# A change to a kernel

A Trainium2 kernel in Tile. Each change is traced through the code before it is run; then its result is given, and at the end why.

## The inputs

From the reference program:

~~~python
D_MODEL = 1024
BATCH = 1
SEQ = 256
DEPTH = 2
ATT_HEADS = 8
ATT_HEAD_DIM = 64
ATT_WIDTH = ATT_HEADS * ATT_HEAD_DIM
MOBA_BLOCK = 256
MOBA_TOPK = 3
MOBA_Q_CHUNK = 32
RET_HEADS = 4
RET_HEAD_DIM = 128
RET_WIDTH = RET_HEADS * RET_HEAD_DIM
RET_CHUNK = 128
ROPE_BASE = 10000.0
IN_PROJ_WIDTH = 3 * ATT_WIDTH + 4 * RET_WIDTH
D_FF = 2816
N_EXPERTS = 8
TOP_K = 2
EXPERT_D_FF = 2816
MOE_GROUP = 128
EPS = 1e-6
kernel_name = "hymba_moba_retnet_moe_adaln"
_drawn_inputs = setup_inputs
def setup_inputs(seed: int = 0) -> dict:
    key = jax.random.key(seed)
    ks = jax.random.split(key, 20)
    n_dense = (DEPTH + 1) // 2
    n_moe = DEPTH // 2
    D = D_MODEL
    def nrm(k, shape, scale):
        return jax.random.normal(k, shape, jnp.float32) * scale
    return {
        "x": nrm(ks[0], (BATCH, SEQ, D), 1.0),
        "c": nrm(ks[1], (BATCH, D), 1.0),
        "norm_mix_g": 1.0 + nrm(ks[2], (DEPTH, D), 0.05),
        "norm_ffn_g": 1.0 + nrm(ks[3], (DEPTH, D), 0.05),
        "ada_w": nrm(ks[4], (DEPTH, D, 6 * D), 0.5 * D ** -0.5),
        "ada_b": nrm(ks[5], (DEPTH, 6 * D), 0.02),
        "w_in": nrm(ks[6], (DEPTH, D, IN_PROJ_WIDTH), D ** -0.5),
        "w_out": nrm(ks[7], (DEPTH, ATT_WIDTH + RET_WIDTH, D), (ATT_WIDTH + RET_WIDTH) ** -0.5),
        "att_out_g": 1.0 + nrm(ks[8], (DEPTH, ATT_WIDTH), 0.05),
        "ret_out_g": 1.0 + nrm(ks[9], (DEPTH, RET_WIDTH), 0.05),
        "ffn_w_gate": nrm(ks[10], (n_dense, D, D_FF), D ** -0.5),
        "ffn_w_up": nrm(ks[11], (n_dense, D, D_FF), D ** -0.5),
        "ffn_w_down": nrm(ks[12], (n_dense, D_FF, D), D_FF ** -0.5),
        "router_w": nrm(ks[13], (n_moe, D, N_EXPERTS), D ** -0.5),
        "moe_w_gate": nrm(ks[14], (n_moe, N_EXPERTS, D, EXPERT_D_FF), D ** -0.5),
        "moe_w_up": nrm(ks[15], (n_moe, N_EXPERTS, D, EXPERT_D_FF), D ** -0.5),
        "moe_w_down": nrm(ks[16], (n_moe, N_EXPERTS, EXPERT_D_FF, D), EXPERT_D_FF ** -0.5),
        "final_norm_g": 1.0 + nrm(ks[17], (D,), 0.05),
    }
def setup_inputs(seed=0):
    import zlib
    import numpy as np
    out = dict(_drawn_inputs(seed))
    spreads = {}
    factors = {'ret_out_g': 3.415, 'att_out_g': 3.289, 'norm_ffn_g': 3.251}
    for name, (base, spread) in spreads.items():
        noise = np.random.default_rng([zlib.crc32(name.encode()), seed]).standard_normal(out[name].shape)
        drawn = base * np.exp(spread * noise) if base else spread * noise
        out[name] = __import__('jax').numpy.asarray(drawn.astype(out[name].dtype))
    for name, factor in factors.items():
        out[name] = (out[name] * factor).astype(out[name].dtype)
    return out
~~~

## The kernel

This version passes the check below. Parts that the changes do not touch are left out, as marked.

~~~python
import math
from contextlib import ExitStack
import numpy as np
import concourse.bass as bass
import concourse.tile as tile
from concourse import mybir
from concourse._compat import with_exitstack
F32 = mybir.dt.float32
F32R = mybir.dt.float32r
BF = mybir.dt.bfloat16
I32 = mybir.dt.int32
U32 = mybir.dt.uint32
AF = mybir.ActivationFunctionType
OP = mybir.AluOpType
AX = mybir.AxisListType
D = 1024
KD = 8
NF = 11
NE = 8
EPS = 1e-6
RAW_BUFS = 5
SH1, SC1, G1, SH2, SC2, G2 = range(6)
IN_COLS = {"q_a": 0, "k_a": 512, "v_a": 1024, "q_r": 1536, "k_r": 2048, "v_r": 2560, "g_r": 3072}
IN_ORDER = ("v_a", "v_r", "q_a", "k_a", "q_r", "k_r", "g_r")
def _interleave(pe, ada):
    out, j = [], 0
    for i, u in enumerate(pe):
        out.append(u)
        while j < len(ada) and (j + 1) * len(pe) <= (i + 1) * len(ada):
            out.append(ada[j])
            j += 1
    return out + ada[j:]
def unit_list():
    def ada(l, *vs):
        return [("ada", l, v, u) for v in vs for u in range(4)]
    def w_in(l, order=IN_ORDER):
        us = []
        for n in order:
            kind = "qk" if n in ("q_a", "k_a") else "in"
            us += [(kind, l, IN_COLS[n], h) for h in range(2)]
        return us
    def swiglu(e):
        us = [("gu", e, 0, 0), ("gu", e, 0, 1)]
        for c in range(NF):
            if c + 1 < NF:
                us += [("gu", e, c + 1, 0), ("gu", e, c + 1, 1)]
            us.append(("dn", e, c, 0))
        return us
    def w_out(l):
        return [("out", l, p, n) for p in range(2) for n in range(2)]
    us = []
    for j in range(4):
        us += [("ada0", 0, 0, j), ("ada0", 0, 1, j), ("vq", 0, 0, j)]
        if j % 2:
            us.append(("in", 0, IN_COLS["k_a"], j // 2))
    us += _interleave(w_in(0, ("v_r", "q_r", "k_r", "g_r")), ada(0, G1, SH2))
    a, wo = ada(0, SC2), w_out(0)
    us += wo[:1] + a[:2] + wo[1:2] + a[2:] + wo[2:]
    us += _interleave(swiglu(-1), ada(0, G2) + ada(1, SH1, SC1, G1, SH2, SC2))
    us += _interleave(w_in(1), ada(1, G2)) + w_out(1)
    for e in range(NE):
        us += swiglu(e)
    return us
UNITS = unit_list()
N_MAIN = len(UNITS)
C_C, C_NMG, C_NFG, C_AG, C_RG, C_RW, C_AB = 0, 8, 24, 40, 48, 56, 120
N_COLS = 216
K_ID, K_COS, K_SIN, K_DM, K_TRI, K_IOTA, K_I8, K_FOLD = 0, 128, 384, 640, 1664, 1792, 1920, 1928
N_K = K_FOLD + 64
# ... lines 70 to 81 left out
):
    nc = tc.nc
    V, S, PE, PL = nc.vector, nc.scalar, nc.tensor, nc.gpsimd
    cst = ctx.enter_context(tc.tile_pool(name="cst", bufs=1))
    sb = ctx.enter_context(tc.tile_pool(name="sb", bufs=1))
    pp = ctx.enter_context(tc.tile_pool(name="pp", bufs=1, space=bass.MemoryType.PSUM))
    ctx.enter_context(tc.manual_schedule())
    def big(tag, shape, dt=F32, bufs=1):
        return sb.tile(shape, dt, tag=tag, name=tag, bufs=bufs)
    def small(n, tag, bufs=2, dt=F32):
        return sb.tile([128, n], dt, tag=tag, name=tag, bufs=bufs)
    class Ring:
        def __init__(self, tiles):
            self.tiles, self.i = tiles, 0
        def __call__(self):
            t = self.tiles[self.i % len(self.tiles)]
            self.i += 1
            return t
    def pool_bank():
        return pp.tile([128, 512], F32, tag="mm", name="mm", bufs=4)
    src = {"mm": pool_bank}
    def bank(tag="mm"):
        if tag == "mm":
            return src["mm"]()
        return pp.tile([128, 512], F32, tag=tag, name=tag, bufs=1)
    raws = [cst.tile([128, 2048], F32, name=f"raw{i}") for i in range(RAW_BUFS)]
    his = [cst.tile([128, 2048], F32R, name=f"hi{i}") for i in range(3)]
    los = [cst.tile([128, 2048], F32R, name=f"lo{i}") for i in range(3)]
    acc_t, acc_done = {}, []
    class Stream:
        dma = split = part = ready = used = held = 0
        def copy(self):
            o = Stream()
            o.__dict__.update(self.__dict__)
            return o
        def load(self):
            if self.dma < N_MAIN:
                nc.sync.dma_start(raws[self.dma % RAW_BUFS], w[self.dma])
                self.dma += 1
        def can_step(self):
            if self.split >= N_MAIN:
                return False
            return UNITS[self.split][0].startswith("ada") or self.ready < self.used + 3 - self.held
        def step(self):
            u = UNITS[self.split]
            t = raws[self.split % RAW_BUFS]
            p = self.part
            last = 1
            if u[0] == "ada":
                _, l, v, q = u
                if q == 0 and p == 0:
                    acc_t[l, v] = big("acc", [128, D], F32, 2)
                    if v in (G1, G2):
                        gates[l, v] = big("gate", [128, D], F32, 2)
                        nc.scalar.dma_start(gates[l, v], bass.AP(tensor=ada_b.tensor,
                                                                 offset=ada_b.offset + (6 * l + v) * D,
                                                                 ap=[[0, 128], [1, D]]))
                mul_acc(acc_t[l, v], t[:, p * D:(p + 1) * D], 2 * q + p)
                if q == 3 and p == 1:
                    acc_done.append((l, v, self.used + 2))
            elif u[0] == "ada0":
                _, _, h, j = u
                mul_acc(acc_t[j], t[:, p * 512:(p + 1) * 512], 4 * h + p)
                last = 3
            else:
                c = slice(p * D, (p + 1) * D)
                hi, lo = his[self.ready % 3][:, c], los[self.ready % 3][:, c]
                S.activation(hi, t[:, c], AF.Copy)
                V.tensor_tensor(lo, t[:, c], hi.bitcast(F32), OP.subtract)
                self.ready += p
            self.part += 1
            if p == last:
                self.part = 0
                self.split += 1
                self.load()
        def get(self, n=1):
            self.held = 0
            while self.ready < self.used + n:
                self.step()
            us = [(his[(self.used + i) % 3], los[(self.used + i) % 3]) for i in range(n)]
            self.used += n
            self.held = n
            return us
    cur = {"st": Stream()}
    def get(n=1):
        us = cur["st"].get(n)
        return us if n > 1 else us[0]
    def pump(n=1, free=0):
        st = cur["st"]
        st.held -= free
        if n and st.ready <= st.used and st.held < 2:
            n += 1
        for _ in range(n):
            if st.can_step():
                st.step()
    def mul_acc(a, wt, k):
        if k == 0:
            V.tensor_scalar(a, wt, csilu[:, 0:1], None, op0=OP.mult)
        else:
            V.scalar_tensor_tensor(a, wt, csilu[:, k:k + 1], a, op0=OP.mult, op1=OP.add)
    xs = cst.tile([128, 2, D], F32)
    ct = cst.tile([128, N_COLS], F32)
    kt = cst.tile([128, N_K], F32)
    kbt = cst.tile([128, 256], BF)
    S.dma_start(ct, cols)
    S.dma_start(kt[:, 0:128], kf[:, 0:128])
    xr = x.rearrange("(t p) d -> p t d", p=128)
    for t in range(2):
        nc.sync.dma_start(xs[:, t], xr[:, t])
    for _ in range(RAW_BUFS):
        cur["st"].load()
    ident = kt[:, K_ID:K_ID + 128]
    cosb = kt[:, K_COS:K_COS + 256].rearrange("p (t c) -> p t c", t=2)
    sinb = kt[:, K_SIN:K_SIN + 256].rearrange("p (t c) -> p t c", t=2)
    dmask = kt[:, K_DM:K_DM + 1024].rearrange("p (h c) -> p h c", h=4)
    tri = kt[:, K_TRI:K_TRI + 128]
    iota = kt[:, K_IOTA:K_IOTA + 128]
    iota8 = kt[:, K_I8:K_I8 + 8]
    fold = kt[:, K_FOLD:K_FOLD + 64]
    identb = kbt[:, 0:128]
    cmask = kbt[:, 128:256]
    ones = cst.tile([128, 128], F32)
    PL.memset(ones, 1.0)
    mhalf = cst.tile([128, 8], F32)
    PL.memset(mhalf, -0.5)
    for p in range(2):
        a = big("acc", [128, D], F32, 2)
        for q in range(2):
            acc_t[2 * p + q] = a[:, 512 * q:512 * q + 512]
    csilu = cst.tile([128, 8], F32)
    S.activation(csilu, ct[:, C_C:C_C + 8], AF.Silu)
    gates = {}
    ab = {(l, i): cst.tile([128, 16], F32, name=f"ab{l}{i}") for l in range(2) for i in range(2)}
    def bias_cols(l, v, ps, k0, k1):
        t = ab[l, 0 if v < 3 else 1]
        b0 = C_AB + 48 * l + 8 * v
        bias = ct[:, b0 + k0:b0 + k1]
        if v in (SH1, SH2):
            V.tensor_tensor(t[:, 8 + k0:8 + k1], ps, bias, OP.add)
        else:
            g0 = (C_NMG if v == SC1 else C_NFG) + 8 * l
            V.scalar_tensor_tensor(t[:, k0:k1], ps, 1.0, bias, op0=OP.add, op1=OP.add)
            V.tensor_tensor(t[:, k0:k1], t[:, k0:k1], ct[:, g0 + k0:g0 + k1], OP.mult)
    def red_cols(l, v, tag="mm"):
        a = acc_t[l, v]
        ps = bank(tag)
        for k in range(KD):
            PE.matmul(ps[:, k:k + 1], a[:, k * 128:(k + 1) * 128], ones[:, 0:1], start=True, stop=True)
        bias_cols(l, v, ps[:, 0:8], 0, 8)
    def red_gate(l, v, tag="mm"):
        a, g = acc_t[l, v], gates[l, v]
        for n in range(2):
            c = slice(n * 512, (n + 1) * 512)
            ps = bank(tag)
            PE.matmul(ps, ones, a[:, c], start=True, stop=True)
            V.tensor_tensor(g[:, c], ps, g[:, c], OP.add)
    def flush_acc(now=False, tag="mm"):
        while acc_done and (now or acc_done[0][2] <= cur["st"].used):
            l, v, _ = acc_done.pop(0)
            (red_gate if v in (G1, G2) else red_cols)(l, v, tag)
            if (l, v) == (1, SC2):
                router_prep()
    def rstd(ss, n, width):
        v = small(8, "rv", 4)
        r = small(8, "rr", 4)
        V.tensor_scalar(v[:, :n], ss[:, :n], 1.0 / width, EPS, op0=OP.mult, op1=OP.add)
        PL.tensor_tensor(r[:, :n], v[:, :n], mhalf[:, :n], op=OP.pow)
        return r
    def x_rstd(t):
        ss = small(3, "ss", 4)
        for n in range(2):
            j = big("wp", [128, 512], F32, 4)
            S.activation(j, xs[:, t, n * 512:(n + 1) * 512], AF.Square, accum_out=ss[:, n:n + 1])
        V.tensor_tensor(ss[:, 2:3], ss[:, 0:1], ss[:, 1:2], OP.add)
        return rstd(ss[:, 2:3], 1, D)
    def x_scale(t, r, eng=None):
        xn = []
        for b in range(2):
            xb = big("wf", [128, 512], F32, 3)
            src_x = xs[:, t, b * 512:(b + 1) * 512]
            if eng is S:
                S.activation(xb, src_x, AF.Copy, scale=r[:, 0:1])
            else:
                V.tensor_scalar(xb, src_x, r[:, 0:1], None, op0=OP.mult)
            xn.append(xb)
        return xn
    def x_transpose(t, xn):
        bs = []
        for b in range(2):
            ps = bank(("da", "db", "dc", "dd")[2 * t + b])
            for k in range(4):
                PE.transpose(ps[:, k * 128:(k + 1) * 128], xn[b][:, k * 128:(k + 1) * 128], ident)
            bs.append(ps)
        return bs
    def split_store(hf, hi, lo):
        V.tensor_copy(hi, hf)
        V.tensor_tensor(lo, hf, hi.bitcast(F32), OP.subtract)
    def norm_affine(bs, t, key, hh, hl):
        a = ab[key]
        for b in range(2):
            hf = big("wp", [128, 4, 128], F32, 4)
            for k in range(4):
                kk = 4 * b + k
                S.activation(hf[:, k, :], bs[b][:, k * 128:(k + 1) * 128], AF.Identity,
                             bias=a[:, 8 + kk:9 + kk], scale=a[:, kk:kk + 1])
            sl = (slice(None), slice(4 * b, 4 * b + 4), slice(t * 128, (t + 1) * 128))
            split_store(hf, hh[sl], hl[sl])
    def mm3(ps, xh, xl, wh, wl, first, last):
        PE.matmul(ps, xh, wh, start=first, stop=False)
        PE.matmul(ps, xh, wl, start=False, stop=False)
        PE.matmul(ps, xl, wh, start=False, stop=last)
    def cut(u, k):
        return u[0].rearrange("p (k n) -> p k n", k=k), u[1].rearrange("p (k n) -> p k n", k=k)
    fills = []
    def tick(n=1):
        if fills:
            f = fills.pop(0)
            if f is not None:
                f()
        pump(n)
    def hT_pair(tag_h="H", tag_l="L"):
        return big(tag_h, [128, 8, 256], F32R), big(tag_l, [128, 8, 256], F32R)
    def residual(t, n, ps, g):
        c = slice(n * 512, (n + 1) * 512)
        tmp = big("wp", [128, 512], F32, 4)
        V.tensor_tensor(tmp, ps, g[:, c], OP.mult)
        V.tensor_tensor(xs[:, t, c], xs[:, t, c], tmp, OP.add)
    def mixer(l, hh, hl, begin, after):
        def tok(t, k):
            return hh[:, k, t * 128:(t + 1) * 128], hl[:, k, t * 128:(t + 1) * 128]
        def tok_unit(ps, u, half, t):
            wh, wl = cut(u, 4)
            for kk in range(4):
                k = 4 * half + kk
                xh, xl = tok(t, k)
                mm3(ps[t], xh, xl, wh[:, kk], wl[:, kk], k == 0, k == 7)
                if kk % 2:
                    tick()
        def tok_chunk(ps=None, halves=(0, 1)):
            ps = ps or [bank(), bank()]
            for half in halves:
                u = get()
                for t in range(2):
                    tok_unit(ps, u, half, t)
                flush_acc()
            return ps
        def tr_evac(dst, m0, ps, scale):
            S.activation(dst[:, m0:m0 + 2, :], ps.rearrange("p (m n) -> p m n", m=2), AF.Copy, scale=scale)
        def tr_mm(o, wh, wl, c, k, kk, skip=False):
            PE.matmul(o, wh[:, kk, c], hh[:, k, :], start=k == 0 and not skip, stop=False, skip_group_check=True)
            PE.matmul(o, wl[:, kk, c], hh[:, k, :], start=False, stop=False, skip_group_check=True)
            PE.matmul(o, wh[:, kk, c], hl[:, k, :], start=False, stop=k == 7, skip_group_check=True)
        def tr_chunk(dst, scale):
            for half in range(2):
# ... lines 336 to 343 left out
                tr_evac(dst, 2 * half, ps, scale)
                flush_acc()
        u1 = big("U1", [128, 2, 2, 512])
        va, oa = u1[:, 0], u1[:, 1]
        u0 = big("U0", [128, 2, 4, 256])
        qT, kT = u0[:, 0], u0[:, 1]
        def put(dst, ps, func=AF.Copy):
            for t in range(2):
                S.activation(dst[:, t], ps[t], func)
        if l == 0:
            pv = [bank("da"), bank("db")]
            pq = [bank("dc"), bank("dd")]
            pk = [bank(), bank()]
            for j in range(4):
                u = begin(j)
                wh, wl = cut(u, 2)
                for part in range(3):
                    wp = (wh, wl, wh)[part]
                    for kk in range(2):
                        k = 2 * j + kk
                        for t in range(2):
                            PE.matmul(pv[t], tok(t, k)[part // 2], wp[:, kk, 0:512],
                                      start=k == 0 and part == 0, stop=k == 7 and part == 2)
                for m in range(4):
                    for kk in range(2):
# ... lines 369 to 371 left out
                if j % 2 == 0:
                    mid0(j)
                else:
                    u = get()
                    wh, wl = cut(u, 4)
                    for m in range(4):
                        for kk in range(4):
                            k = 2 * (j - 1) + kk
                            tr_mm(pk[m // 2][:, (m % 2) * 256:(m % 2) * 256 + 256], wh, wl,
                                  slice(m * 128, (m + 1) * 128), k, kk, skip=m % 2 == 1)
                        if m == 1 and kk == 3:
                            mid0(j)
            put(va, pv)
# ... lines 385 to 420 left out
        def att_t(h):
            ps = bank(("dc", "dd")[h % 2])
            p = Pt.pop(h)
            for b in range(3):
                PE.transpose(ps[:, b * 128:(b + 1) * 128], p[:, b * 128:(b + 1) * 128], ident)
            pT = big("fh", [128, 384], F32, 2)
            S.activation(pT, ps[:, 0:384], AF.Copy)
            TPt[h] = (ps, pT)
        def att_pv(h):
            ps, pT = TPt.pop(h)
            vs = slice(h * 64, (h + 1) * 64)
            PE.matmul(ps[:, 384:448], pT[:, 0:128], va[:, 0, vs], start=True, stop=True)
            PE.matmul(ps[:, 448:512], pT[:, 128:256], va[:, 0, vs], start=True, stop=False)
            PE.matmul(ps[:, 448:512], pT[:, 256:384], va[:, 1, vs], start=False, stop=True)
            V.reciprocal(rs[:, h:h + 9:8], sums[:, h:h + 9:8])
            for t in range(2):
                i = 8 * t + h
                S.activation(oa[:, t, vs], ps[:, 384 + 64 * t:448 + 64 * t], AF.Copy, scale=rs[:, i:i + 1])
        def att_step(i):
            def f():
                if i < 8:
                    att_s(i)
                if 0 <= i - 2 < 8:
                    att_t(i - 2)
                if 0 <= i - 3 < 8:
                    att_pv(i - 3)
            return f
        u4 = {}
        def att_norm():
            ss = small(2, "ssa", 1)
            for t in range(2):
                j = big("wp", [128, 512], F32, 4)
                S.activation(j, oa[:, t, :], AF.Square, accum_out=ss[:, t:t + 1])
            r = rstd(ss, 2, 512)
            for t in range(2):
                V.tensor_scalar(oa[:, t, :], oa[:, t, :], r[:, t:t + 1], None, op0=OP.mult)
        def head_out(srct, t, ps, hi, lo, g0):
            for k in range(4):
                PE.transpose(ps[:, k * 128:(k + 1) * 128], srct[:, t, k * 128:(k + 1) * 128], ident)
            hf = big("wp", [128, 4, 128], F32, 4)
            for k in range(4):
                S.activation(hf[:, k, :], ps[:, k * 128:(k + 1) * 128], AF.Copy, scale=ct[:, g0 + k:g0 + k + 1])
            split_store(hf, hi[:, :, t * 128:(t + 1) * 128], lo[:, :, t * 128:(t + 1) * 128])
        def att_out(t):
            def f():
                if t == 0:
                    u4["a"] = big("U4", [128, 2, 4, 256], F32R)
                o = u4["a"]
                head_out(oa, t, bank(("dc", "dd")[t]), o[:, 0], o[:, 1], C_AG + 4 * l)
            return f
        att = [att_step(i) for i in range(11)] + [att_norm, None, None, att_out(0), att_out(1)]
        def rotary(dst, ps):
            put(dst, ps)
            for t in range(2):
                d4 = dst[:, t].rearrange("p (h c) -> p h c", h=4)
                tmp = big("wp", [128, 4, 128], F32, 4)
                V.tensor_tensor(tmp[:, :, 0:64], d4[:, :, 64:128],
                                sinb[:, t, None, 0:64].to_broadcast([128, 4, 64]), OP.mult)
                V.tensor_tensor(tmp[:, :, 64:128], d4[:, :, 0:64],
                                sinb[:, t, None, 64:128].to_broadcast([128, 4, 64]), OP.mult)
                V.tensor_tensor(d4, d4, cosb[:, t, None, :].to_broadcast([128, 4, 128]), OP.mult)
                V.tensor_tensor(d4, d4, tmp, OP.add)
        rT, sT, inn = {}, {}, {}
        def ret_t(h):
            ps = bank(("da", "db")[h % 2])
            c = slice(h * 128, (h + 1) * 128)
            for i, (s, t) in enumerate(((qr, 0), (qr, 1), (kr, 0), (kr, 1))):
                PE.transpose(ps[:, i * 128:(i + 1) * 128], s[:, t, c], ident)
            r = big("wp", [128, 512], F32, 4)
            S.activation(r, ps, AF.Copy)
            rT[h] = r
        def ret_s(h):
            ps = bank(("dc", "dd")[h % 2])
            r = rT.pop(h)
            PE.matmul(ps[:, 0:256], r[:, 256:384], r[:, 0:256], start=True, stop=True)
            PE.matmul(ps[:, 256:384], r[:, 384:512], r[:, 128:256], start=True, stop=True)
            s = big("fl" if h < 2 else "wf", [128, 384], F32, 2 if h < 2 else 3)
            V.tensor_tensor(s[:, 0:256], ps[:, 0:256], dmask[:, h, :], OP.mult)
            V.tensor_tensor(s[:, 256:384], ps[:, 256:384], dmask[:, h, 0:128], OP.mult)
            sT[h] = s
        def ret_step(i):
            def f():
                if i < 4:
                    ret_t(i)
                if 0 <= i - 1 < 4:
                    ret_s(i - 1)
            return f
        def ret_inner(h):
            if h == 0:
                inn[0], inn[1] = bank("da"), bank("db")
            s = sT.pop(h)
            c = slice(h * 128, (h + 1) * 128)
            PE.matmul(inn[0][:, c], s[:, 0:128], vr[:, 0, c], start=True, stop=True)
            PE.matmul(inn[1][:, c], s[:, 128:256], vr[:, 0, c], start=True, stop=False)
            PE.matmul(inn[1][:, c], s[:, 256:384], vr[:, 1, c], start=False, stop=True)
        rr = {}
        def ret_stats():
            ss = small(8, "ssr", 1)
            for t in range(2):
                j = big("wp", [128, 512], F32, 4)
                for h in range(4):
                    c = slice(h * 128, (h + 1) * 128)
                    S.activation(j[:, c], inn[t][:, c], AF.Square, accum_out=ss[:, 4 * t + h:4 * t + h + 1])
            rr[0] = rstd(ss, 8, 128)
        def ret_mult(t):
            for h in range(4):
                c = slice(h * 128, (h + 1) * 128)
                V.scalar_tensor_tensor(orr[:, t, c], inn[t][:, c], rr[0][:, 4 * t + h:4 * t + h + 1], gr[:, t, c],
                                       op0=OP.mult, op1=OP.mult)
        def ret_out(t):
            if t == 0:
                u4["r"] = big("U0", [128, 2, 4, 256], F32R)
            o = u4["r"]
            head_out(orr, t, bank(("dc", "dd")[t]), o[:, 0], o[:, 1], C_RG + 4 * l)
        att = [None, None] + att
        if l == 0:
            fills.extend(att)
            put(vr, tok_chunk())
        else:
            put(vr, tok_chunk(first, (1,)))
            tr_chunk(qT, 0.125)
            tr_chunk(kT, 1.0)
            fills.extend(att)
        u2 = big("U2", [128, 2, 2, 512])
        qr, kr = u2[:, 0], u2[:, 1]
        orr = qr
        rotary(qr, tok_chunk())
        rotary(kr, tok_chunk())
        fills.extend(ret_step(i) for i in range(5))
        fills.extend([lambda: (ret_inner(0), ret_inner(1)), lambda: (ret_inner(2), ret_inner(3)), ret_stats])
        put(gr, tok_chunk(), AF.Silu)
        pw = {(t, n): bank() for n in range(2) for t in range(2)}
        def out_unit(t, n, o, u, first, last, f=None):
            wh, wl = cut(u, 4)
            c = slice(t * 128, (t + 1) * 128)
            for k in range(4):
                mm3(pw[t, n], o[:, 0, k, c], o[:, 1, k, c], wh[:, k], wl[:, k], first and k == 0, last and k == 3)
                if f is not None and k % 2:
                    f()
        while len(fills) > 4:
            tick()
        ua = get()
        for t in range(2):
            out_unit(t, 0, u4["a"], ua, True, False, tick)
        while fills:
            tick()
        flush_acc(True)
        ub = get()
        g = gates[l, G1]
        ret_mult(0)
        ret_mult(1)
        out_unit(0, 1, u4["a"], ub, True, False)
        ret_out(0)
        out_unit(1, 1, u4["a"], ub, True, False)
        uc, ud = get(2)
        ret_out(1)
        flush_acc(True, "db")
        out_unit(0, 0, u4["r"], uc, False, True)
        residual(0, 0, pw[0, 0], g)
        out_unit(0, 1, u4["r"], ud, False, True)
        residual(0, 1, pw[0, 1], g)
        after(0)
        out_unit(1, 0, u4["r"], uc, False, True)
        after(1)
        pump(2, 1)
        residual(1, 0, pw[1, 0], g)
        out_unit(1, 1, u4["r"], ud, False, True)
        residual(1, 1, pw[1, 1], g)
        after(2)
        pump(2, 1)
    class Norm:
        def __init__(self, key):
            self.key, self.r, self.b, self.h = key, {}, {}, None
        def stats(self, t, eng=None):
            self.r[t] = x_scale(t, x_rstd(t), eng)
        def trans(self, t):
            self.b[t] = x_transpose(t, self.r[t])
        def affine(self, t):
            if self.h is None:
                self.h = hT_pair()
            norm_affine(self.b[t], t, self.key, *self.h)
        def after(self, i):
            if i == 0:
                self.stats(0)
            elif i == 1:
                self.trans(0)
                self.affine(0)
            else:
                self.stats(1)
        def late(self, i):
            if i == 1:
                self.trans(1)
                self.affine(1)
        def tok(self, t):
            hh, hl = self.h
            c = slice(t * 128, (t + 1) * 128)
            return hh[:, :, c], hl[:, :, c]
    def gu_pass(ps, xh, xl, u, half):
        wh, wl = cut(u, 4)
        for kk in range(4):
            k = 4 * half + kk
            mm3(ps, xh[:, k], xl[:, k], wh[:, kk], wl[:, kk], k == 0, k == 7)
            if kk % 2:
                pump()
# ... lines 625 to 630 left out
    def gu_evac(ps):
        f = ring["wf"]()
        S.activation(f[:, 0:256], ps[:, 0:256], AF.Silu)
        V.tensor_tensor(f[:, 256:512], f[:, 0:256], ps[:, 256:512], OP.mult)
        return f
    def gu_trans(fs):
        n = len(fs)
        ps = bank()
        p4 = ps[:, :256 * n].rearrange("p (k t c) -> p k t c", k=2, t=n)
        for t, f in enumerate(fs):
            for k in range(2):
                PE.transpose(p4[:, k, t, :], f[:, 256 + k * 128:384 + k * 128], ident)
# ... lines 643 to 647 left out
    def down_mm(dn, fh, fl, u, c):
        wh, wl = cut(u, 2)
        for j in range(2):
            ns = slice(j * 512, (j + 1) * 512)
            for k in range(2):
                mm3(dn[j], fh[:, k], fl[:, k], wh[:, k, ns], wl[:, k, ns], c == 0 and k == 0, c == NF - 1 and k == 1)
            pump()
    def dense_ffn(nm, after):
        dn = [[bank("da"), bank("db")], [bank("dc"), bank("dd")]]
        fs, ft = {}, {}
        def evac(c, pss):
            fs[c] = [gu_evac(ps) for ps in pss]
        def gu(c, pss, halves):
            for half in halves:
                u = get()
                for t in range(2):
                    gu_pass(pss[t], *nm.tok(t), u, half)
                    if half == 1 and c == NF - 1:
                        fs.setdefault(c, []).append(gu_evac(pss[t]))
                if half == halves[0]:
                    ft[c - 1] = gu_trans(fs.pop(c - 1))
                flush_acc()
            if c < NF - 1:
                evac(c, pss)
        def down(c, t, u):
            if t is not None and c == NF - 1:
                fh, fl = ft[c, t]
                down_mm(dn[t], fh[:, :, 0], fl[:, :, 0], u, c)
            else:
                fh, fl = ft[c]
                for tt in range(2) if t is None else (t,):
                    down_mm(dn[tt], fh[:, :, tt], fl[:, :, tt], u, c)
        us = get(3)
        p0, p1 = [bank(), bank()], [bank(), bank()]
        for t in range(2):
            for half in range(2):
                gu_pass(p0[t], *nm.tok(t), us[half], half)
            fs.setdefault(0, []).append(gu_evac(p0[t]))
            if t == 0:
                nm.late(1)
            gu_pass(p1[t], *nm.tok(t), us[2], 0)
        pump(2, 3)
        gu(1, p1, (1,))
        down(0, None, get())
        for c in range(1, NF - 2):
            gu(c + 1, [bank(), bank()], (0, 1))
            down(c, None, get())
            flush_acc()
        gu(NF - 1, [bank(), bank()], (0, 1))
        c = NF - 1
        flush_acc(True)
        u9, u10 = get(2)
        g = gates[0, G2]
        for t in range(2):
            ft[c, t] = gu_trans([fs[c][t]])
            down(c - 1, t, u9)
            if t == 1:
                pump(2, 1)
                after(1)
            down(c, t, u10)
            residual(t, 0, dn[t][0], g)
            residual(t, 1, dn[t][1], g)
            after(0 if t == 0 else 2)
    rp = {}
    def router_prep():
        a = ab[1, 1]
        rw = ct[:, C_RW:C_RW + 64].rearrange("p (k e) -> p k e", e=8)
        aw = cst.tile([128, 8, 8], F32, name="aw")
        V.tensor_tensor(aw, rw, a[:, 0:8, None].to_broadcast([128, 8, 8]), OP.mult)
        ps = bank()
        for k in range(8):
            PE.matmul(ps[:, 0:8], a[:, 8 + k:9 + k].to_broadcast([128, 128]), rw[:, k, :], start=k == 0, stop=k == 7)
        bw = cst.tile([128, 8], F32, name="bw")
        V.tensor_copy(bw, ps[:, 0:8])
        rp["aw"], rp["bw"] = aw, bw
    hh, hl = hT_pair()
    xT = big("U4", [128, 8, 256])
    hf0 = big("wp", [128, 2, 256], F32, 4)
    def ada0(j):
        st = cur["st"]
        while st.split <= UNITS.index(("ada0", 0, 1, j)):
            st.step()
    def red0(j):
        ps = bank()
        for i in range(4):
            PE.matmul(ps[:, i:i + 1], acc_t[j][:, i * 128:(i + 1) * 128], ones[:, 0:1], start=True, stop=True)
        bias_cols(0, SH1, ps[:, 0:2], 2 * j, 2 * j + 2)
        bias_cols(0, SC1, ps[:, 2:4], 2 * j, 2 * j + 2)
    def begin0(j):
        a = ab[0, 0]
        if j == 0:
            nm = Norm((0, 0))
            for t in range(2):
                nm.stats(t, S)
            for t in range(2):
                nm.trans(t)
                for b in range(2):
                    S.activation(xT[:, 4 * b:4 * b + 4, t * 128:(t + 1) * 128],
                                 nm.b[t][b].rearrange("p (k c) -> p k c", k=4), AF.Copy)
            ada0(0)
            red0(0)
        u = get()
        for k in range(2 * j, 2 * j + 2):
            ac, bc = a[:, k:k + 1], a[:, 8 + k:9 + k]
            S.activation(hh[:, k], xT[:, k], AF.Identity, bias=bc, scale=ac)
            V.tensor_scalar(hf0[:, k % 2], xT[:, k], ac, bc, op0=OP.mult, op1=OP.add)
        k = slice(2 * j, 2 * j + 2)
        V.tensor_tensor(hl[:, k], hf0, hh[:, k].bitcast(F32), OP.subtract)
        return u
    def mid0(j):
        if j < 3:
            ada0(j + 1)
            red0(j + 1)
        if j == 2:
            S.dma_start(kt[:, 128:N_K], kf[:, 128:N_K])
            S.dma_start(kbt, kb)
    nm = Norm((0, 1))
    mixer(0, hh, hl, begin0, nm.after)
    nm1 = Norm((1, 0))
    dense_ffn(nm, nm1.after)
    xnh, xnl, xt1 = {}, {}, {}
    rt = cst.tile([128, 96], F32)
    lg, m8, msk = rt[:, 0:16], rt[:, 16:32], rt[:, 32:48]
    idf, wts, tw, pos = rt[:, 48:52], rt[:, 52:60], rt[:, 60:76], rt[:, 76:92]
    idx = cst.tile([128, 16], U32)
    sel = cst.tile([128, 2, 2, 8], F32)
    rmo = {}
    def moe_stats(t):
        rmo[t] = x_rstd(t)
    def moe_logits(t):
        if t == 0:
            xt1["t"] = big("H", [128, 8, 256])
        xT = xt1["t"]
        for b in range(2):
            ps = bank(("da", "db", "dc", "dd")[2 * t + b])
            for k in range(4):
                kk = 4 * b + k
                PE.transpose(ps[:, k * 128:(k + 1) * 128], xs[:, t, kk * 128:(kk + 1) * 128], ident)
            S.activation(xT[:, 4 * b:4 * b + 4, t * 128:(t + 1) * 128], ps.rearrange("p (k c) -> p k c", k=4), AF.Copy)
        ps = bank("dc" if t == 0 else "da")
        for k in range(8):
            PE.matmul(ps[:, 0:8], xT[:, k, t * 128:(t + 1) * 128], rp["aw"][:, k, :], start=k == 0, stop=k == 7)
        s = slice(8 * t, 8 * t + 8)
        V.scalar_tensor_tensor(lg[:, s], ps[:, 0:8], rmo[t][:, 0:1], rp["bw"], op0=OP.mult, op1=OP.add)
        V.max(m8[:, s], lg[:, s])
        V.max_index(idx[:, s], m8[:, s], lg[:, s])
        V.tensor_copy(idf[:, 2 * t:2 * t + 2], idx[:, 8 * t:8 * t + 2])
        for j in range(2):
            V.tensor_scalar(sel[:, t, j], iota8, idf[:, 2 * t + j:2 * t + j + 1], None, op0=OP.is_equal)
        V.tensor_tensor(msk[:, s], sel[:, t, 0], sel[:, t, 1], OP.add)
    def moe_xn(t):
        if t == 0:
            xnh[0] = big("U1", [128, 2, D], F32R)
            xnl[0] = big("U3", [128, 2, D], F32R)
        S.activation(xnh[0][:, t], xs[:, t], AF.Copy, scale=rmo[t][:, 0:1])
        V.scalar_tensor_tensor(xnl[0][:, t], xs[:, t], rmo[t][:, 0:1], xnh[0][:, t].bitcast(F32),
                               op0=OP.mult, op1=OP.subtract)
    def moe_after(i):
        if i == 0:
            moe_stats(0)
        elif i == 1:
            moe_logits(0)
        else:
            moe_stats(1)
            moe_xn(0)
# ... lines 813 to 823 left out
    cnt = cst.tile([128, 1], F32)
    cnti = cst.tile([128, 9], I32)
    V.tensor_copy(cnti[:, 0:8], ps[:, 16:24])
    V.tensor_reduce(cnt, ps[:, 16:24], AX.X, OP.max)
    V.tensor_copy(cnti[:, 8:9], cnt)
    dns = [[bank("da"), bank("db")], [bank("dc"), bank("dd")]]
    src["mm"] = Ring([pool_bank() for _ in range(4)])
    ring["wf"] = Ring([big("wf", [128, 512], F32, 3) for _ in range(3)])
    ring["fh"] = Ring([big("fh", [128, 512], F32R, 2) for _ in range(2)])
# ... lines 833 to 847 left out
    for o in ohp:
        PL.tensor_copy(o[:, 0, 0:1], ones[:, 0:1])
    for t in src["mm"].tiles + dns[0] + dns[1]:
        V.memset(t[:, 0:1], 0.0)
    def onehots(p):
        o = ohp[p % 2]
        for t in range(2):
            for i in range(2):
                c = 8 * t + 2 * p + i
                V.tensor_scalar(o[:, t, i * 128:(i + 1) * 128], iota, pos[:, c:c + 1], msk[:, c:c + 1],
                                op0=OP.is_equal, op1=OP.mult)
    def gather_mm(r, k, o0, o1):
        c = slice(k * 128, (k + 1) * 128)
        PE.matmul(r, xnh[:, 0, c], o0, start=True, stop=False)
        PE.matmul(r, xnl[:, 0, c], o0, start=False, stop=False)
        PE.matmul(r, xnh[:, 1, c], o1, start=False, stop=False)
        PE.matmul(r, xnl[:, 1, c], o1, start=False, stop=True)
# ... lines 865 to 876 left out
    def softmax2():
        V.tensor_tensor(wts[:, 0:2], m8[:, 1:16:8], m8[:, 0:16:8], OP.subtract)
        S.activation(wts[:, 2:4], wts[:, 0:2], AF.Exp)
        V.tensor_scalar(wts[:, 4:6], wts[:, 2:4], 1.0, None, op0=OP.add)
        V.reciprocal(wts[:, 6:8], wts[:, 4:6])
        V.tensor_tensor(wts[:, 2:4], wts[:, 2:4], wts[:, 6:8], OP.mult)
        for t in range(2):
            s = slice(8 * t, 8 * t + 8)
            V.tensor_scalar(tw[:, s], sel[:, t, 0], wts[:, 6 + t:7 + t], None, op0=OP.mult)
            V.scalar_tensor_tensor(tw[:, s], sel[:, t, 1], wts[:, 2 + t:3 + t], tw[:, s],
                                   op0=OP.mult, op1=OP.add)
    onehots(0)
    for b in range(4):
        gather(0, b)
    softmax2()
    def y_evac(dn):
        for j in range(2):
            c = slice(j * 512, (j + 1) * 512)
            S.activation(ys[0][:, c], dn[j], AF.Copy)
            V.tensor_tensor(ys[1][:, c], dn[j], ys[0][:, c].bitcast(F32), OP.subtract)
    def slot_trans(o0, o1):
        ps = bank()
        PE.transpose(ps[:, 0:128], o0.bitcast(F32), ident)
        PE.transpose(ps[:, 128:256], o1.bitcast(F32), ident)
        S.activation(oTs, ps[:, 0:256], AF.Copy)
    def expert_slots(e):
        o = ohp[(e // 2) % 2]
        i = slice((e % 2) * 128, (e % 2) * 128 + 128)
        slot_trans(o[:, 0, i], o[:, 1, i])
    def combine(e, t, n):
        ps = bank()
        c = slice(n * 512, (n + 1) * 512)
        ts = slice(t * 128, (t + 1) * 128)
        PE.matmul(ps, oTs[:, ts], ys[0][:, c], start=True, stop=False)
        PE.matmul(ps, oTs[:, ts], ys[1][:, c], start=False, stop=True)
        i = 8 * t + e
        V.scalar_tensor_tensor(facc[:, t, c], ps, tw[:, i:i + 1], facc[:, t, c], op0=OP.mult, op1=OP.add)
    oo = ring["fl"].tiles[0][:, 256:512].rearrange("p (t c) -> p t c", t=2)
    fo = Ring([f[:, 256:512].rearrange("p (k c) -> p k c", k=2) for f in ring["fh"].tiles])
    def over_slots(e, base):
        for t in range(2):
            c = 8 * t + e
            p1 = rt[:, 92 + t:93 + t]
            V.tensor_scalar(p1, pos[:, c:c + 1], -float(base), None, op0=OP.add)
            for i in range(2):
                V.tensor_scalar(oo[:, t, i * 64:(i + 1) * 64], iota[:, 0:64], p1, msk[:, c:c + 1],
                                op0=OP.is_equal, op1=OP.mult)
    def over_gather(b):
        ps = bank()
        hf = ring["wp"]()[:, 0:256].rearrange("p (k c) -> p k c", k=4)
        for j in range(4):
            gather_mm(ps[:, j * 64:(j + 1) * 64], 4 * b + j, oo[:, 0, 0:64], oo[:, 1, 0:64])
        for j in range(4):
            k = 4 * b + j
            S.activation(hf[:, j], ps[:, j * 64:(j + 1) * 64], AF.Identity,
                         bias=a2[:, 8 + k:9 + k], scale=a2[:, k:k + 1])
        split_store(hf, xo[:, 4 * b:4 * b + 4, 0:64], xo[:, 4 * b:4 * b + 4, 64:128])
    def over_gu(ps, u, half):
        wh, wl = cut(u, 4)
        for kk in range(4):
            k = 4 * half + kk
            PE.matmul(ps, xo[:, k], wh[:, kk], start=k == 0, stop=False)
            PE.matmul(ps, xo[:, k], wl[:, kk], start=False, stop=k == 7)
    def over_evac(ps):
        f = ring["wp"]()
        S.activation(f, ps, AF.Copy)
        return f
    def over_trans(f):
        ps = bank()
        for i in range(4):
            PE.matmul(ps[:, i * 64:(i + 1) * 64], f[:, i * 128:(i + 1) * 128], fold, start=True, stop=True)
        s = ring["wf"]()
        S.activation(s[:, 0:128], ps[:, 0:128], AF.Silu)
        V.tensor_tensor(s[:, 128:256], s[:, 0:128], ps[:, 128:256], OP.mult)
        f2 = fo()
        split_store(s[:, 128:256].rearrange("p (k c) -> p k c", k=2), f2[:, :, 0:64], f2[:, :, 64:128])
        return f2
    def over_down(dn, f2, u, c):
        wh, wl = cut(u, 2)
        for j in range(2):
            ns = slice(j * 512, (j + 1) * 512)
            for k in range(2):
                PE.matmul(dn[j], f2[:, k], wh[:, k, ns], start=c == 0 and k == 0, stop=False)
                PE.matmul(dn[j], f2[:, k], wl[:, k, ns], start=False, stop=c == NF - 1 and k == 1)
    def expert(e, over):
        hh, hl = xgp[(e // 2) % 2]
# ... lines 963 to 965 left out
        if e:
            fills.append(lambda: (y_evac(do), expert_slots(e - 1)))
            fills.append(None)
            for t in range(2):
                for n in range(2):
                    fills.append(lambda t=t, n=n: combine(e - 1, t, n))
        if e % 2 == 1 and e < NE - 1:
            p = e // 2 + 1
            fills.extend([] if over else [None] * 8)
            fills.append(lambda: onehots(p))
            for b in range(4):
                fills.append(lambda b=b: gather(p, b))
        if over:
            tick(0)
# ... lines 980 to 983 left out
        def gu(c):
            ps = bank()
            po = bank() if over else None
            for half in range(2):
                u = get()
                gu_pass(ps, xh, xl, u, half)
                if half == 0 and c - 1 in fs:
                    ft[c - 1] = gu_trans([fs.pop(c - 1)])
                if over:
                    over_gu(po, u, half)
                    if half == 0 and c - 1 in os:
                        ot[c - 1] = over_trans(os.pop(c - 1))
                else:
                    tick(0)
            fs[c] = gu_evac(ps)
            if over:
                os[c] = over_evac(po)
        gu(0)
        for c in range(NF):
            if c + 1 < NF:
                gu(c + 1)
            if c in fs:
                ft[c] = gu_trans([fs.pop(c)])
            if c in os:
                ot[c] = over_trans(os.pop(c))
            u = get()
            fh, fl = ft.pop(c)
            down_mm(dn, fh[:, :, 0], fl[:, :, 0], u, c)
            if over:
                over_down(do, ot.pop(c), u, c)
            tick(0)
        while fills:
            tick(0)
        if over:
            y_evac(do)
            slot_trans(oo[:, 0], oo[:, 1])
            for t in range(2):
                for n in range(2):
                    combine(e, t, n)
    for e in range(NE):
        n_e = nc.values_load(cnti[0:1, e:e + 1], min_val=0, max_val=256)
        keep = cur["st"]
        with tc.If(n_e > 128, preferred_fallthrough_block=False) as cmp:
            cur["st"] = keep.copy()
            expert(e, True)
        with cmp.Else():
            cur["st"] = keep
            expert(e, False)
    y_evac(dns[(NE - 1) % 2])
    expert_slots(NE - 1)
    for t in range(2):
        for n in range(2):
            combine(NE - 1, t, n)
    over = nc.values_load(cnti[0:1, 8:9], min_val=0, max_val=256)
    with tc.If(over > 192):
        first = N_MAIN - NE * 33
        n_raw = [0]
        for e in range(NE):
            over_slots(e, 192)
            for b in range(2):
                over_gather(b)
            dn = dns[0]
            def raw(kind, c, h):
                i = UNITS.index((kind, e, c, h), first)
                t = raws[n_raw[0] % RAW_BUFS]
                j = n_raw[0] % 3
                n_raw[0] += 1
                nc.sync.dma_start(t, w[i])
                S.activation(his[j], t, AF.Copy)
                V.tensor_tensor(los[j], t, his[j].bitcast(F32), OP.subtract)
                return his[j], los[j]
            for c in range(NF):
                ps = bank()
# ... lines 1057 to 1066 left out
    S.dma_start(fg, bass.AP(tensor=final_g.tensor, offset=final_g.offset, ap=[[0, 128], [1, D]]))
    g = gates[1, G2]
    xo2 = big("L", [128, 2, D])
    for t in range(2):
        V.tensor_tensor(facc[:, t], facc[:, t], g, OP.mult)
        V.tensor_tensor(xs[:, t], xs[:, t], facc[:, t], OP.add)
        ss = small(3, "ss", 4)
        S.activation(xo2[:, t], xs[:, t], AF.Square, accum_out=ss[:, 0:1])
        r = rstd(ss, 1, D)
        V.scalar_tensor_tensor(xo2[:, t], xs[:, t], r[:, 0:1], fg, op0=OP.mult, op1=OP.mult)
        nc.sync.dma_start(out[t * 128:(t + 1) * 128, :], xo2[:, t])
def pack_weights(inputs):
    ada, w_in, w_out = inputs["ada_w"], inputs["w_in"], inputs["w_out"]
    res = np.empty((len(UNITS), 128, 2048), np.float32)
    for i, (kind, a, b, c) in enumerate(UNITS):
        if kind == "ada":
            blk = ada[a, 256 * c:256 * c + 256, b * D:(b + 1) * D].reshape(2, 128, D)
        elif kind == "ada0":
            rows = slice(512 * b, 512 * b + 512)
            d = res[i].reshape(128, 4, 2, 256)
            for j, v in enumerate((SH1, SC1)):
                c0 = v * D + 256 * c
                d[:, :, j] = ada[0, rows, c0:c0 + 256].reshape(4, 128, 256).transpose(1, 0, 2)
            continue
        elif kind == "vq":
            rows = slice(256 * c, 256 * c + 256)
            d = res[i].reshape(128, 2, 2, 512)
            for j, n in enumerate(("v_a", "q_a")):
                d[:, :, j] = w_in[a, rows, IN_COLS[n]:IN_COLS[n] + 512].reshape(2, 128, 512).transpose(1, 0, 2)
            continue
        elif kind == "in":
            blk = w_in[a, 512 * c:512 * c + 512, b:b + 512].reshape(4, 128, 512)
        elif kind == "qk":
            blk = w_in[a, :, b + 256 * c:b + 256 * c + 256].reshape(8, 128, 256)
        elif kind == "out":
            blk = w_out[a, 512 * b:512 * b + 512, 512 * c:512 * c + 512].reshape(4, 128, 512)
        else:
            if a < 0:
                wg, wu, wd = (inputs["ffn_w_" + n][0] for n in ("gate", "up", "down"))
            else:
                wg, wu, wd = (inputs["moe_w_" + n][0, a] for n in ("gate", "up", "down"))
            if kind == "gu":
# ... lines 1109 to 1119 left out
    def put(c, a):
        res[:, c:c + a.size // 128] = a.reshape(-1, 128).T
# ... lines 1122 to 1154 left out
def kernel(**inputs):
    import concourse.bacc as bacc
    from concourse.bass_utils import run_bass_kernel_spmd
    inputs = {k: np.asarray(v) for k, v in inputs.items()}
    nc = bacc.Bacc("TRN2", target_bir_lowering=False, num_devices=1)
# ... lines 1160 to 1169 left out
    args = [nc.dram_tensor(n, a.shape, mybir.dt.from_np(a.dtype), kind="ExternalInput").ap()
            for n, a in arrays.items()]
    args.append(nc.dram_tensor("out_0_dram", (256, D), F32, kind="ExternalOutput").ap())
# ... lines 1173 to 1177 left out
~~~

## The check

Each version is built for the chip and then run in the instruction-level simulator with its race detector on. The run must end, and the outputs must be finite and agree with the reference within bounds. A version can fail by a data race, a semaphore race, a deadlock, NaN or inf, wrong values, a read of memory that it has not written, or a refusal by the build. The simulator fills memory that was never written with NaN and refuses most reads of bytes that still belong to an earlier tile. Tile gives a tile its slot at its first write; tiles of one tag take their slots in the order in which the code first writes them, while other ready work may be reordered; a deadlock over slots is found when the kernel is built.

## Change 1, to the kernel above

~~~diff
--- before.py
+++ after.py
@@ -1,3 +1,4 @@
+import copy
 import math
 from contextlib import ExitStack
 import numpy as np
@@ -108,24 +109,36 @@
     his = [cst.tile([128, 2048], F32R, name=f"hi{i}") for i in range(3)]
     los = [cst.tile([128, 2048], F32R, name=f"lo{i}") for i in range(3)]
     acc_t, acc_done = {}, []
+    ada_ok = {(0, G1), (0, G2)}
     class Stream:
-        dma = split = part = ready = used = held = 0
+        def __init__(self):
+            self.dma = self.ready = self.used = self.held = 0
+            self.free, self.slot = list(range(RAW_BUFS)), {}
+            self.todo = {a: [i for i, u in enumerate(UNITS) if u[0].startswith("ada") == a] for a in (False, True)}
+            self.part = {False: 0, True: 0}
         def copy(self):
-            o = Stream()
-            o.__dict__.update(self.__dict__)
-            return o
+            return copy.deepcopy(self)
         def load(self):
-            if self.dma < N_MAIN:
-                nc.sync.dma_start(raws[self.dma % RAW_BUFS], w[self.dma])
+            while self.free and self.dma < N_MAIN:
+                self.slot[self.dma] = self.free.pop(0)
+                nc.sync.dma_start(raws[self.slot[self.dma]], w[self.dma])
                 self.dma += 1
-        def can_step(self):
-            if self.split >= N_MAIN:
+        def ada_next(self):
+            return UNITS[self.todo[True][0]]
+        def can_ada(self):
+            if not self.todo[True] or self.todo[True][0] >= self.dma:
                 return False
-            return UNITS[self.split][0].startswith("ada") or self.ready < self.used + 3 - self.held
-        def step(self):
-            u = UNITS[self.split]
-            t = raws[self.split % RAW_BUFS]
-            p = self.part
+            k, l, v, q = self.ada_next()
+            if k == "ada" and q == 0 and self.part[True] == 0:
+                return len(acc_done) < 2 and (v not in (G1, G2) or (l, v) in ada_ok)
+            return True
+        def can_pe(self):
+            return bool(self.todo[False]) and self.todo[False][0] < self.dma and self.ready < self.used + 3 - self.held
+        def step(self, ada):
+            i = self.todo[ada][0]
+            u = UNITS[i]
+            t = raws[self.slot[i]]
+            p = self.part[ada]
             last = 1
             if u[0] == "ada":
                 _, l, v, q = u
@@ -149,15 +162,15 @@
                 S.activation(hi, t[:, c], AF.Copy)
                 V.tensor_tensor(lo, t[:, c], hi.bitcast(F32), OP.subtract)
                 self.ready += p
-            self.part += 1
+            self.part[ada] = (p + 1) % (last + 1)
             if p == last:
-                self.part = 0
-                self.split += 1
+                self.todo[ada].pop(0)
+                self.free.append(self.slot.pop(i))
                 self.load()
         def get(self, n=1):
             self.held = 0
             while self.ready < self.used + n:
-                self.step()
+                self.step(self.todo[False][0] >= self.dma)
             us = [(his[(self.used + i) % 3], los[(self.used + i) % 3]) for i in range(n)]
             self.used += n
             self.held = n
@@ -172,8 +185,12 @@
         if n and st.ready <= st.used and st.held < 2:
             n += 1
         for _ in range(n):
-            if st.can_step():
-                st.step()
+            if st.can_pe() and (st.ready <= st.used + 1 or st.part[False] or not st.can_ada()):
+                st.step(False)
+            elif st.can_ada():
+                st.step(True)
+            elif st.can_pe():
+                st.step(False)
     def mul_acc(a, wt, k):
         if k == 0:
             V.tensor_scalar(a, wt, csilu[:, 0:1], None, op0=OP.mult)
@@ -188,8 +205,7 @@
     xr = x.rearrange("(t p) d -> p t d", p=128)
     for t in range(2):
         nc.sync.dma_start(xs[:, t], xr[:, t])
-    for _ in range(RAW_BUFS):
-        cur["st"].load()
+    cur["st"].load()
     ident = kt[:, K_ID:K_ID + 128]
     cosb = kt[:, K_COS:K_COS + 256].rearrange("p (t c) -> p t c", t=2)
     sinb = kt[:, K_SIN:K_SIN + 256].rearrange("p (t c) -> p t c", t=2)
@@ -235,6 +251,12 @@
             ps = bank(tag)
             PE.matmul(ps, ones, a[:, c], start=True, stop=True)
             V.tensor_tensor(g[:, c], ps, g[:, c], OP.add)
+    def finish(l, v, tag="mm"):
+        st = cur["st"]
+        while st.todo[True] and UNITS[st.todo[True][0]][1:3] <= (l, v):
+            st.step(True)
+            flush_acc(False, tag)
+        flush_acc(True, tag)
     def flush_acc(now=False, tag="mm"):
         while acc_done and (now or acc_done[0][2] <= cur["st"].used):
             l, v, _ = acc_done.pop(0)
@@ -564,7 +586,7 @@
             out_unit(t, 0, u4["a"], ua, True, False, tick)
         while fills:
             tick()
-        flush_acc(True)
+        finish(l, G1)
         ub = get()
         g = gates[l, G1]
         ret_mult(0)
@@ -574,7 +596,7 @@
         out_unit(1, 1, u4["a"], ub, True, False)
         uc, ud = get(2)
         ret_out(1)
-        flush_acc(True, "db")
+        finish(l, G2 if l else SC2, "db")
         out_unit(0, 0, u4["r"], uc, False, True)
         residual(0, 0, pw[0, 0], g)
         out_unit(0, 1, u4["r"], ud, False, True)
@@ -695,7 +717,7 @@
             flush_acc()
         gu(NF - 1, [bank(), bank()], (0, 1))
         c = NF - 1
-        flush_acc(True)
+        finish(1, SC2)
         u9, u10 = get(2)
         g = gates[0, G2]
         for t in range(2):
@@ -725,8 +747,8 @@
     hf0 = big("wp", [128, 2, 256], F32, 4)
     def ada0(j):
         st = cur["st"]
-        while st.split <= UNITS.index(("ada0", 0, 1, j)):
-            st.step()
+        while st.todo[True][0] <= UNITS.index(("ada0", 0, 1, j)):
+            st.step(True)
     def red0(j):
         ps = bank()
         for i in range(4):
@@ -764,7 +786,9 @@
     nm = Norm((0, 1))
     mixer(0, hh, hl, begin0, nm.after)
     nm1 = Norm((1, 0))
+    ada_ok.add((1, G1))
     dense_ffn(nm, nm1.after)
+    ada_ok.add((1, G2))
     xnh, xnl, xt1 = {}, {}, {}
     rt = cst.tile([128, 96], F32)
     lg, m8, msk = rt[:, 0:16], rt[:, 16:32], rt[:, 32:48]
@@ -1026,9 +1050,11 @@
         with tc.If(n_e > 128, preferred_fallthrough_block=False) as cmp:
             cur["st"] = keep.copy()
             expert(e, True)
+            over_st = cur["st"]
         with cmp.Else():
             cur["st"] = keep
             expert(e, False)
+        assert over_st.__dict__ == keep.__dict__
     y_evac(dns[(NE - 1) % 2])
     expert_slots(NE - 1)
     for t in range(2):
~~~

### Trace

1. Hunks, in order.
 - `import copy`: a module name.
 - `Stream`: one `split` counter becomes two queues, `todo[False]` (matmul units) and `todo[True]` (ada units). `raws` slots come from a `free` list recorded in `slot`. `ada_ok` is new. Touches `raws` (5 slots), `his`/`los` (3), tags `acc` (2) and `gate` (2).
 - `get`, `pump`: choose which queue to step.
 - Initial load: one call instead of five.
 - `finish`: new; drains ada units, then flushes. It replaces three `flush_acc(True)` calls, with tags `mm`, `db`, `mm`.
 - `ada0`: loops on `todo[True][0]`.
 - `ada_ok.add` twice, around `dense_ffn`.
 - `over_st` and an assert on stream state.

2. Names. Does `copy.deepcopy` inside method `copy` find the method? A class body's names are not in the scope of its methods, so it finds the imported module. The attributes are ints, lists and dicts, and deepcopy keeps them equal. `pump(n, free)` uses its parameter and `st.held`; the attribute `self.free` is separate.

3. Raw slots, first trips. Units: 0 a00, 1 a10, 2 v0, 3 a01, 4 a11, 5 v1, 6 k0, 7 a02, 8 a12, 9 v2, 10 a03, 11 a13, 12 v3, 13 k1. `load()` fills slots 0..4 with 0..4.
 - `ada0(0)` steps units 0 and 1, four parts each (`last = 3`, `(p + 1) % 4`), which loads 5 and 6. `get` steps 2 and loads 7.
 - `mid0(0)` steps 3, 4 and loads 8, 9. `begin0(1)` takes 5 and loads 10; the key `get` takes 6 and loads 11.
 - `mid0(1)` steps 7, 8 and loads 12, 13; `begin0(2)` takes 9; `mid0(2)` steps 10, 11.
 Every `self.slot[i]` exists. A refill DMA is emitted after the split or multiply that reads the old bytes, so the tracked dependency orders it. Lines 369 to 371 are left out; no printed line pumps in this loop.

4. Matmul order. Can `his` be filled out of order? `todo[False]` keeps UNITS order, `ready` advances after the second half, and `can_pe` keeps `ready < used + 3 - held`. The halves of one unit stay in `part[False]`, so an ada step between them does not disturb `his[self.ready % 3]`. Each `get` receives the unit it received before.

5. Missing slot. `finish` steps ada units without testing `self.dma`; does `self.slot[i]` raise KeyError?
 - `finish(0, G1)`: G1 and SH2 lie before `wo[0]`, which `ua = get()` has already split. Loads go in index order, so all are loaded.
 - `finish(0, SC2)`: the SC2 units lie before `wo[2]`, taken as `uc`.
 - `finish(1, SC2)`: 33 matmul units and 24 ada units; after matmul unit i, floor(24i/33) ada units are placed. After 31 used units that is 22; number 23 follows `dn` 9 and number 24 follows `dn` 10. So the last ada may be unloaded on entry. Only two matmul units can stand unsplit before it, holding two of five slots; each finished ada frees a slot and `load` fills every free one. It is loaded by the time it is next.
 - `finish(1, G2)`: w_in(1) has 14 matmul units with ada after the 4th, 7th, 11th and 14th, all ahead of w_out.
 No KeyError.

6. `acc`, two buffers. A third unreduced accumulator would wait for a reduction emitted later. `can_ada` starts one only with `len(acc_done) < 2`; only one is in progress at a time, so the new tile is at most the second live one. Two paths skip that test: `get` and `finish`.
 - `get` steps ada only if the next matmul unit is unloaded, so five ada units fill the slots. In mixer 0, units before `wo[0]` contain only G1 and SH2: two tiles. After `finish(0, G1)` flushes, those before `wo[2]` are SH2 and SC2: again two. In dense, ada are sparser than matmul units, and an entry is flushed once `used` grows by 2, so a blocked start clears well before four more ada are loaded behind it.
 - `finish(0, SC2)`: SH2 and SC2 at most.
 - `finish(1, SC2)`: at used = 31 the ada queue can lag by at most the five slots. G1 is units 13..16, SH2 17..20, SC2 21..24. With the worst lag, G1 ends around used = 29 and its mark 31 is met by the `flush_acc()` in the last `gu` or the one inside `finish`. That leaves SH2 and SC2.
 - The two ada0 tiles: (0, G1) comes after a13 in the queue, and `red0(3)` follows `ada0(3)` with no pump between.

7. `gate`, two buffers. (1, G1) reuses the slot of (0, G1), last read by `residual(1, 1, ...)` in mixer 0; `ada_ok.add((1, G1))` stands after that call. (1, G2) reuses (0, G2), last read by the final residual in `dense_ffn`; its add stands after. The `get` bypass cannot start (1, G2) early: its first unit lies behind four w_in(1) units, which cannot all be past while dense runs.

8. Readers of the reduced values. `norm_affine` with `ab[0, 1]` runs in `after(1)`, after `finish(0, SC2)`. `gates[0, G2]`, `ab[1, 0]`, `gates[1, G1]` and `router_prep` are complete after `finish(1, SC2)`, since (0, 5) <= (1, 4), before the residuals and `after(1)`. `gates[1, G2]` is complete after `finish(1, G2, "db")`. All written before use, and the sums run in the same q order.

9. PSUM. The reductions inside `finish` use the tags of the removed calls. At `finish(l, G1)`, `pw[0, 0]` and `pw[1, 0]` hold two of four `mm` banks; `pw[·, 1]` have no first write yet, so two banks remain to cycle through. `db` is free: `ret_mult` has read `inn[1]`. `ps` starts each group with `start=True`; per the Trainium skill's PSUM page that clears the bits of the whole bank, and red_cols' eight one-matmul groups accumulate nothing across one another.

10. The assert. By then `todo[True]` is empty. Branches differ by `over_*` work and `tick(0)`; `pump(0)` steps nothing, since `if n and` fails and the range is empty. The gets and `pump()` calls in `gu_pass` and `down_mm` match. Parts of `expert` are left out; printed lines give equal states, so either branch leaves the same raws, `his` and pending loads.

11. Weighing. The riskiest new access is the first write of a third `acc` tile. `return len(acc_done) < 2 and ...` closes the pumped case, and the placement of units relative to `finish` closes the unguarded ones. The remaining doubt is the exact pump counts in left-out lines and a lag in dense, which would surface as a slot deadlock at build. The forecast is a pass.

Verdict before the run: it passes the check (chance of passing: 85 in 100).

### Result

The version passed the check.

## Why change 1 passed

A near version read memory that it had not written, or went out of bounds:

~~~text
RuntimeError: Attempt to read data for sbuf tensor ab01_99 (id: 27) accessed memory that's uninitialized
~~~

From that version to this one:

~~~diff
--- before.py
+++ after.py
@@ -252,4 +252,10 @@
             PE.matmul(ps, ones, a[:, c], start=True, stop=True)
             V.tensor_tensor(g[:, c], ps, g[:, c], OP.add)
+    def finish(l, v, tag="mm"):
+        st = cur["st"]
+        while st.todo[True] and UNITS[st.todo[True][0]][1:3] <= (l, v):
+            st.step(True)
+            flush_acc(False, tag)
+        flush_acc(True, tag)
     def flush_acc(now=False, tag="mm"):
         while acc_done and (now or acc_done[0][2] <= cur["st"].used):
@@ -581,5 +587,5 @@
         while fills:
             tick()
-        flush_acc(True)
+        finish(l, G1)
         ub = get()
         g = gates[l, G1]
@@ -591,5 +597,5 @@
         uc, ud = get(2)
         ret_out(1)
-        flush_acc(True, "db")
+        finish(l, G2 if l else SC2, "db")
         out_unit(0, 0, u4["r"], uc, False, True)
         residual(0, 0, pw[0, 0], g)
@@ -712,5 +718,5 @@
         gu(NF - 1, [bank(), bank()], (0, 1))
         c = NF - 1
-        flush_acc(True)
+        finish(1, SC2)
         u9, u10 = get(2)
         g = gates[0, G2]
~~~

The change could most easily have broken at the ada reductions. In the passing kernel one `split` counter walked `UNITS` in order, so fetching `wo[2]` as `uc` forced all four (0, SC2) units through `mul_acc` first. `flush_acc(True, "db")` then wrote the rest of `ab[0, 1]`.

With two queues, `get` steps `self.todo[False][0] >= self.dma`: an ada unit runs only when the next matmul unit is unloaded. `pump` also prefers matmul units while `st.ready <= st.used + 1`. Ada work can therefore lag, and `flush_acc(True)` reduces only what is already in `acc_done`.

The near version kept those three plain flushes. Its message names `ab01_99`, which is `ab[0, 1]`, holding the SH2 and SC2 columns of layer 0. The likely reader is `norm_affine`, through `nm.after`; the message does not name the instruction.

Here `finish(l, G2 if l else SC2, "db")` loops `while st.todo[True] and UNITS[...][1:3] <= (l, v)`, so SH2 and SC2 are summed and flushed before `after(1)`. The rule comes from the check and its message: bytes must be written before they are read. With `l` = 1 the same line drains (1, G2); `finish(l, G1)` and `finish(1, SC2)` do the same for the remaining gates and for layer 1's columns; leaving out only one of them is not run.

On a chip. No chip run of this version is shown, and a pass in the simulator leaves that open.

The trace in hindsight. The forecast was right. Step 8 decided it, with step 5: `norm_affine` reads `ab[0, 1]` in `after(1)`, behind `finish(0, SC2)`, and every unit that `finish` steps is loaded. Recounted: 33 matmul and 24 ada units, 22 ada after 31 matmul units, and ada after the 4th, 7th, 11th and 14th of w_in(1) all agree.

In step 6, "around used = 29" is an estimate, not a count. Step 11 ranked a third `acc` tile above the late reduction that broke the near version. The pass settles its doubt about a slot deadlock at build. Step 10 rested partly on left-out lines of `expert`, and step 3 on those at the `m` loop.

To carry over. When one in-order work queue is split in two, list each consumer that relied on the old order to have the other queue's work done, and check that a drain up to a named unit, not merely a flush of finished work, stands before its read.
